# A change to a kernel

A Trainium2 kernel in Tile. Each change is traced through the code before it is run; then its result is given, and at the end why.

## The inputs

From the reference program:

~~~python
D_MODEL = 1024
BATCH = 1
SEQ = 256
DEPTH = 1
SB_HEADS = 8
SB_HEAD_DIM = 64
SB_WIDTH = SB_HEADS * SB_HEAD_DIM
SB_BLOCK = 128
GLA_HEADS = 4
GLA_DK = 64
GLA_DV = 128
GLA_KW = GLA_HEADS * GLA_DK
GLA_VW = GLA_HEADS * GLA_DV
GLA_RANK = 16
GLA_TAU = 16.0
GLA_CHUNK = 64
D_FF = 2816
CONV_WIDTH = 3
EPS = 1e-6
IN_SIZES = (SB_WIDTH, SB_WIDTH, SB_WIDTH,
            GLA_KW, GLA_KW, GLA_VW, GLA_VW,
            GLA_RANK,
            D_MODEL, D_MODEL)
IN_TOTAL = sum(IN_SIZES)
D_POOL = D_MODEL // 2
POOL_WINDOWS = (2, 4, 8, 16)
N_POOL_GROUPS = len(POOL_WINDOWS)
POOL_GROUP_DIM = D_POOL // N_POOL_GROUPS
V_HEAD_DIM = 64
N_HEADS = (D_MODEL // 2) // V_HEAD_DIM
D_ATTN = N_HEADS * V_HEAD_DIM
D_MIX = D_POOL + D_ATTN
QK_NOPE_DIM = 64
QK_ROPE_DIM = 32
QK_DIM = QK_NOPE_DIM + QK_ROPE_DIM
Q_LORA_RANK = D_MODEL // 4
KV_LORA_RANK = D_MODEL // 8
ROPE_THETA = 10000.0
Q_BLOCK = 128
D_IN_PROJ = D_POOL + Q_LORA_RANK + KV_LORA_RANK + QK_ROPE_DIM
N_EXPERTS = 32
def setup_inputs(seed=0):
    out = dict(first_inputs(seed))
    for name, value in second_inputs(seed + 1).items():
        if name != "x":
            out[name + "_2"] = value
    return out
def setup_inputs(seed=0):
    import zlib
    import numpy as np
    out = dict(_drawn_inputs(seed))
    spreads = {}
    factors = {'b_gate': 2.955, 'conv_b': 3.005, 'b_gate_up_2': 8.0, 'b_down_2': 8.0, 'b_router_2': 3.091}
    for name, (base, spread) in spreads.items():
        noise = np.random.default_rng([zlib.crc32(name.encode()), seed]).standard_normal(out[name].shape)
        drawn = base * np.exp(spread * noise) if base else spread * noise
        out[name] = __import__('jax').numpy.asarray(drawn.astype(out[name].dtype))
    for name, factor in factors.items():
        out[name] = (out[name] * factor).astype(out[name].dtype)
    return out
~~~

## The kernel

This version passes the check below. Parts that the changes do not touch are left out, as marked.

~~~python
from contextlib import ExitStack
import numpy as np
import concourse.bass as bass
import concourse.tile as tile
from concourse import mybir
F32 = mybir.dt.float32
F32R = mybir.dt.float32r
BF16 = mybir.dt.bfloat16
I32 = mybir.dt.int32
U32 = mybir.dt.uint32
AF = mybir.ActivationFunctionType
OP = mybir.AluOpType
AX = mybir.AxisListType
PSUM = bass.MemoryType.PSUM
PE = mybir.EngineType.PE
P = 128
T = 256
D = 1024
DC = 8
NF = 22
NE = 32
CAP = 64
EPS = 1e-6
NEG = -1.0e30
RING_A = 3
RING_B = 2
RING_X = 2
RING_C = 4
RING = RING_A + RING_B + RING_X + RING_C
HOT = 16
HOT_FROM = 4
HOT_TO = 30
QSCALE = 96.0 ** -0.5
ALPHA = 1.702
LIMIT = 7.0
VEC = {}
# ... lines 37 to 42 left out
NVEC = _n
CST = {}
# ... lines 45 to 49 left out
NCST = _n
# ... lines 51 to 63 left out
TWO_PI = 6.283185307179586
MAGIC = 12582912.0
PI_LO = 3.1415925
TWO_PI_PARTS = (6.28125, 0.0019350051879882812, 3.0199159795074593e-07)
W_IN_ORDER = (("gqk", 1536), ("gv", 2048), ("sbq", 0), ("sbk", 512), ("sbv", 1024), ("gr", 2560),
# ... lines 69 to 72 left out
    def put(name, v):
        (a, b), m = (CST[name], c) if name in CST else (CS1[name], c1)
        m[:, a:b] = v
    put("suf", np.where(i[:, None] >= i[None, :], -1.0, 0.0))
    same = (i[:, None] // 64) == (i[None, :] // 64)
# ... lines 78 to 155 left out
def build(nc, tc, a, out, dump=lambda name, ap: None, upto=99):
    ctx = ExitStack()
    mm = nc.tensor.matmul
    act = nc.scalar.activation
    vtt = nc.vector.tensor_tensor
    vts = nc.vector.tensor_scalar
    stt = nc.vector.scalar_tensor_tensor
    with ctx:
        enter = ctx.enter_context
        enter(tc.manual_schedule(engines={PE, mybir.EngineType.SP}))
        cp = enter(tc.tile_pool(name="cp", bufs=1))
        ring = [enter(tc.tile_pool(name="ra", bufs=RING_A))] * RING_A
        rx = enter(tc.tile_pool(name="rx", bufs=RING_X))
        aux = enter(tc.tile_pool(name="aux", bufs=4, space=PSUM))
        front = ExitStack()
        fenter = front.enter_context
        mmp = fenter(tc.tile_pool(name="mm", bufs=4, space=PSUM))
        hls = [fenter(tc.tile_pool(name="hl", side="right", bufs=2))] * 2
        fc = fenter(tc.tile_pool(name="fc", side="right", bufs=1))
        rs = fenter(tc.tile_pool(name="rs", side="right", bufs=1))
        phase = ExitStack()
        ctx.push(phase)
        def table(name, after=None):
            phase.close()
            with tc.issue_after(after.ins) if after else ExitStack():
                pre = tc.keep_in_program_order(nc.scalar.preload_act_table_set(name))
            phase.enter_context(tc.issue_after(pre.ins if hasattr(pre, "ins") else pre))
        LNEXP = "natural_log_exp_and_others"
        table(LNEXP)
        def load(pool, name, shape, ap, rows=P):
            t = pool.tile(shape, F32, name=name)
            nc.sync.dma_start(out=t if rows == P else t[0:rows, :], in_=ap)
            return t
        def ring_tile():
            ring.append(ring.pop(0))
            return ring[-1].tile([P, 4096], F32, name="w")
        def wload(ap, n=4096):
            t = ring_tile()
            nc.sync.dma_start(out=t[:, :n], in_=ap)
            return t
# ... lines 196 to 209 left out
        def bank(pool, name):
            return pool.tile([P, 512], F32, name=name)
        xs = ExitStack()
        hl0 = hls[0]
        hls.append(xs.enter_context(tc.tile_pool(name="hx", side="right", bufs=1)))
        def hl_tiles(shape, name=""):
            hls.append(hls.pop(0))
            return [hls[-1].tile(shape, F32R, name=name + n) for n in ("hi", "lo")]
        xhl = rx.tile([P, 4096], F32, name="w")
        halves = [xhl[:, i * 2048:(i + 1) * 2048].rearrange("p (k t) -> p k t", k=DC).bitcast(F32R) for i in range(2)]
        xsq = rx.tile([P, 4096], F32, name="w")
# ... lines 221 to 228 left out
        gf2 = load(cp, "gf2", [P, 2 * DC], a["gf2"])
        cst1 = load(fc, "cst1", [P, NCS1], a["cst1"])
        def vec(name, j=0, n=1):
            s = VEC[name][0]
            return vecs[:, s + j:s + j + n]
        def const(name):
            (s, e), t = (CST[name], cst) if name in CST else (CS1[name], cst1)
            return t[:, s:e]
        def const2(name):
            s, e = CS2[name]
            return cst2[:, s:e]
        ident = const2("ident")
        ones = cp.tile([P, P], F32, name="ones")
        nc.vector.memset(ones, 1.0)
        def rstd(ps, n, name, y=None):
            u = rs.tile([P, T], F32, name="rs_u")
            l = rs.tile([P, T], F32, name="rs_l")
            if y is None:
                y = rs.tile([P, T], F32, name=name)
# ... lines 248 to 255 left out
        def split(src, n, name=""):
            hi, lo = hl_tiles([P, n], name)
            act(hi, src, AF.Copy)
            vtt(lo, src, hi[:].bitcast(F32), op=OP.subtract)
            return hi, lo
        def split3(src, k, n):
            hi, lo = hl_tiles([P, 1024])
            hv = hi[:].rearrange("p (k n) -> p k n", k=k)
            lv = lo[:].rearrange("p (k n) -> p k n", k=k)
            act(hv, src, AF.Copy)
            vtt(lv, src, hv.bitcast(F32), op=OP.subtract)
            return hv, lv
        def unit_b(ps, hv, lv, xh, xl, nk, k0=0, k1=None, start=True):
            ks = range(k0, nk if k1 is None else k1)
            for k in ks:
                mm(ps, hv[:, k, :], xh[:, k, :], start=start and k == 0, stop=False, skip_group_check=True)
                mm(ps, hv[:, k, :], xl[:, k, :], start=False, stop=False, skip_group_check=True)
            for k in ks:
                mm(ps, lv[:, k, :], xh[:, k, :], start=False, stop=k == nk - 1, skip_group_check=True)
# ... lines 275 to 315 left out
        def run(gen):
            for _ in gen:
                pass
        def fill(gens, n):
            for _ in range(n):
                while gens:
                    try:
                        next(gens[0])
                        break
                    except StopIteration:
                        gens.pop(0)
        def colsum(sq, nk, ps, start=True, stop=True):
            for k in range(nk):
                mm(ps, ones, sq[:, k, :], start=start and k == 0, stop=stop and k == nk - 1, skip_group_check=True)
# ... lines 330 to 338 left out
        ap1 = ats.enter_context(tc.tile_pool(name="ap1", side="right", bufs=1))
        tp = ats.enter_context(tc.tile_pool(name="tp", side="right", bufs=2))
        cst = load(ap1, "cst", [P, NCST], a["cst"])
        nones = ap1.tile([P, P], F32R, name="nones")
        suf = ap1.tile([P, P], F32R, name="suf")
# ... lines 344 to 348 left out
        def s2():
            return ap1.tile([P, 512], F32, name="s2", bufs=3)
# ... lines 351 to 353 left out
        gqk = ap1.tile([P, 4, T], F32, name="gqk")
        gq, gk = gqk[:, 0:2, :], gqk[:, 2:4, :]
        vv = ap1.tile([P, 4, 512], F32, name="vv")
        gv, sbv = vv[:, 0:2, :], vv[:, 2:4, :]
        qk = ap1.tile([P, 8, T], F32, name="qk")
        sbq, sbk = qk[:, 0:4, :], qk[:, 4:8, :]
        gr = ap1.tile([P, 4, T], F32, name="gr")
        gates = ap1.tile([P, 16, T], F32, name="gates")
        r0 = rs.tile([P, T], F32, name="r")
        rcol = fc.tile([P, 2], F32, name="rcol")
        r0b = r0[:].unsqueeze(1).to_broadcast([P, 2, T])
        def ev_cols(dst, scale=None):
            def f(j, ps):
                o, i = dst[:, 2 * j:2 * j + 2, :], ps[:].rearrange("p (a t) -> p a t", a=2)
                if scale is None:
                    vtt(o, i, r0b, op=OP.mult)
                else:
                    stt(o, i, scale, r0b, op0=OP.mult, op1=OP.mult)
            return f
        def ev_gqk(j, ps):
            ev_cols((gq, gk)[j], (0.125, None)[j])(0, ps)
        def ev_rows(dst):
            def f(tt, ps):
                act(dst[:, tt, :], ps, AF.Copy, scale=rcol[:, tt:tt + 1])
            return f
        def later(f):
            yield from f()
# ... lines 381 to 388 left out
        wgs = tuple(ap1.tile([P, DC, 16], F32R, name=n) for n in ("wgh", "wgl"))
# ... lines 390 to 393 left out
        gaT = ap1.tile([16, T], F32, name="gaT")
        vtt(gaT, gaps[:16, :T], r0[0:16, :], op=OP.mult)
        rps = bank(aux, "aux")
        for tt in range(2):
# ... lines 398 to 412 left out
        for tt in range(2):
# ... lines 414 to 417 left out
        ls = ap1.tile([P, 2, 256], F32, name="ls")
# ... lines 419 to 429 left out
        cums = ap1.tile([P, 2, 4, 64], F32, name="ls")
# ... lines 431 to 433 left out
        qdki = ap1.tile([P, 4, T], F32, name="qdki")
        qd, ki = qdki[:, 0:2, :], qdki[:, 2:4, :]
        ke = ap1.tile([P, 2, T], F32, name="ke")
        fl = lambda t: (t if isinstance(t, bass.AP) else t[:]).rearrange("p k t -> p (k t)")
        dec = ap1.tile([P, 2, 4], F32, name="dec")
        act(e1, cumf, AF.Exp)
        vtt(fl(qd), fl(gq), e1, op=OP.mult)
        e2 = s2()
        act(e2, cumf, AF.Exp, scale=-1.0)
        vtt(fl(ki), fl(gk), e2, op=OP.mult)
# ... lines 444 to 448 left out
        vtt(fl(ke), fl(gk), e3, op=OP.mult)
        fill(fillers, 2)
        gm = ap1.tile([P, 1, 128], I32, name="gm")
        nc.vector.tensor_copy(gm[:, 0, :], const("glamask"))
        attT = ap1.tile([P, 2, 4, 128], F32, name="attT")
        nc.gpsimd.memset(attT, 0.0)
        kps = bank(aux, "aux")
        for tt in range(2):
# ... lines 457 to 467 left out
        ket = ap1.tile([P, 2, 2, 128], F32, name="ls")
# ... lines 469 to 484 left out
        S = ap1.tile([P, 3, 2, 128], F32, name="S")
# ... lines 486 to 504 left out
        og_s = ap1.tile([P, 2, 2, T], F32, name="gqk")
        gsq = ap1.tile([P, 2, 512], F32, name="attT")
# ... lines 507 to 514 left out
        gl = ap1.tile([P, 2, 512], F32, name="qdki")
# ... lines 516 to 521 left out
        bmask = ap1.tile([P, 128], BF16, name="bmask")
        nc.vector.tensor_copy(bmask, const("sbmask"))
        bid = fc.tile([P, 128], BF16, name="bid")
        nc.vector.tensor_copy(bid, ident)
        sh = ap1.tile([P, 4, T], F32R, name="sh")
        sl = ap1.tile([P, 4, T], F32R, name="sl")
        fill(fillers, 5)
        def sb_z(h):
# ... lines 530 to 537 left out
            l = tp.tile([P, 512], F32, name="t1")[:, :384]
            sp = tp.tile([P, 512], F32, name="t2")[:, :384]
# ... lines 540 to 543 left out
            parts = [ap1.tile([P, 384], F32R, name="sph", bufs=2), tp.tile([P, 512], F32R, name="t3")[:, :384]]
# ... lines 545 to 548 left out
        def sb_c(z, parts):
            for i, sp in enumerate(parts):
                mm(z[:, 0:256], suf, sp[:, 0:256], start=False, stop=False, skip_group_check=True)
                mm(z[:, 128:256], nones, sp[:, 256:384], start=False, stop=False, skip_group_check=True)
                mm(z[:, 256:384], suf, sp[:, 256:384], start=False, stop=i == 1, skip_group_check=True)
            w = tp.tile([P, 512], F32, name="t3")[:, :384]
            sb_step.append(act(w, z[:, :384], AF.Exp))
            return w
        def sb_o(h, w, ops):
            o = ops[(h % 2) * 64:(h % 2) * 64 + 64, 0:256]
            mm(o, sbv[:, 0, h * 64:(h + 1) * 64], w[:, 0:256], start=True, stop=False, skip_group_check=True)
            mm(o[:, 128:256], sbv[:, 1, h * 64:(h + 1) * 64], w[:, 256:384], start=False, stop=True,
               skip_group_check=True)
        def sb():
            for p in range(4):
                zz = [sb_z(2 * p + i) for i in range(2)]
                yield
                ww = [sb_c(*v) for v in zz]
                yield
                o = bank(mmp, "mm")
                for i in range(2):
                    sb_o(2 * p + i, ww[i], o)
                act(sh[:, p, :], o[:, :T], AF.Copy)
                vtt(sl[:, p, :], o[:, :T], sh[:, p, :].bitcast(F32), op=OP.subtract)
                yield
        gh = ap1.tile([P, 4, T], F32R, name="gqk")
        glo = ap1.tile([P, 4, T], F32R, name="attT")
        def gla_gate(h):
            sg = s2()[:, 0:T]
            act(sg, gr[:, h, :], AF.Exp, scale=-1.0)
            nc.gpsimd.tensor_scalar(sg, sg, 1.0, None, op0=OP.add)
            nc.vector.reciprocal(sg, sg)
            nc.gpsimd.tensor_tensor(gr[:, h, :], gr[:, h, :], sg, op=OP.mult)
            o = gl[:, h % 2, (h // 2) * 256:(h // 2 + 1) * 256]
            stt(o, o, vec("gla_norm", h), gr[:, h, :], op0=OP.mult, op1=OP.mult)
            act(gh[:, h, :], o, AF.Copy)
            vtt(glo[:, h, :], o, gh[:, h, :].bitcast(F32), op=OP.subtract)
# ... lines 586 to 597 left out
        def branch_split(c2):
            return [split3(v[:, :, c2 * 256:(c2 + 1) * 256], 4, 256) for v in wv[::-1]][::-1]
        first = branch_split(0)
        table("silu_and_others")
        posi = ap1.tile([P, T], I32, name="posi")
        nc.sync.dma_start(out=posi, in_=a["pos"].to_broadcast([P, T]))
        rope = const("rope")
        cs = fc.tile([P, T], F32, name="cs")
# ... lines 606 to 620 left out
        bg2 = fc.tile([P, 16], F32, name="bg2")
        vts(bg2, vec("b_gate", 0, 16), 0.5, None, op0=OP.mult)
        dump("ogla", gh.bitcast(F32))
        yh = ap1.tile([P, DC, T], F32R, name="vv")
        yl = ap1.tile([P, DC, T], F32R, name="qk")
        for c2 in range(4):
# ... lines 627 to 634 left out
            ya = tp.tile([P, 512], F32, name="t1")
            yb = tp.tile([P, 512], F32, name="t2")
# ... lines 637 to 647 left out
        xq = tp.tile([P, 2, T], F32, name="t1")
        def ev_out(t0):
            def f(j, ps):
# ... lines 651 to 653 left out
                q = tp.tile([P, 2, T], F32, name="t3")
# ... lines 655 to 670 left out
        def ffn_split(w, i, done=()):
            v = w[:].rearrange("p (k n) -> p k n", k=DC)
            return tuple(zip(*[*done, *[split3(v[:, :, (2 * i + s) * 128:(2 * i + s + 1) * 128], DC, 128)
                                        for s in range(len(done), 2)]]))
# ... lines 675 to 684 left out
        ring.extend([enter(tc.tile_pool(name="rb", side="left", bufs=RING_B))] * RING_B)
        tp = xs.enter_context(tc.tile_pool(name="fp", side="right", bufs=2))
        table("gelu_apprx_tanh_and_others")
        acc = [bank(aux, "aux") for _ in range(4)]
        apad = [tp.tile([P, T + 2], F32, name="apad%d" % i, bufs=1) for i in range(2)]
# ... lines 690 to 692 left out
        def ffn_pair(j, hv, lv):
# ... lines 694 to 698 left out
            g = tp.tile([P, T], F32, name="ffg")
            vtt(g, ps[:, T:2 * T], rf, op=OP.mult)
            b = tp.tile([P, T], F32, name="ffb")
# ... lines 702 to 706 left out
            hi = tp.tile([P, T], F32R, name="ffh", bufs=4)
            lo = tp.tile([P, T], F32R, name="ffl", bufs=4)
# ... lines 709 to 711 left out
        def ffn_out(k, hv, lv, cs=range(8), first=False, last=False):
            hi, lo = actq[k]
            for c in cs:
                o = acc[c // 2][:, (c % 2) * T:(c % 2 + 1) * T]
                w1 = hv[:, c * 128:(c + 1) * 128]
                w2 = lv[:, c * 128:(c + 1) * 128]
                mm(o, w1, hi, start=first and c % 2 == 0, stop=False, skip_group_check=True)
                mm(o, w1, lo, start=False, stop=False, skip_group_check=True)
                mm(o, w2, hi, start=False, stop=last, skip_group_check=True)
# ... lines 721 to 745 left out
        bX = enter(tc.tile_pool(name="bX", side="left", bufs=1))
        bx = ExitStack()
        b2x = bx.enter_context(tc.tile_pool(name="b2x", side="left", bufs=1))
        X = bX.tile([P, DC, T], F32, name="X")
        vh = b2x.tile([P, DC, T], F32R, name="vh")
        vl = b2x.tile([P, DC, T], F32R, name="vl")
        gfa = fc.tile([P, DC], F32, name="gfa")
# ... lines 753 to 761 left out
        for c2 in range(4):
            q = tp.tile([P, 2, 2, T], F32, name="nsq", bufs=2)
# ... lines 764 to 767 left out
            for i in range(2):
                q_ = tp.tile([P, T], F32, name=("ffh", "ffl")[i], bufs=4)
                vtt(q_, q[:, i, 0, :], q[:, i, 1, :], op=OP.add)
                sums.append(q_)
        y12 = b2x.tile([P, 2, T], F32, name="y12")
        r1, r12 = y12[:, 0, :], y12[:, 1, :]
        r12b = r12.unsqueeze(1).to_broadcast([P, 2, T])
        def norms():
# ... lines 776 to 779 left out
            u12 = tp.tile([P, 2, T], F32, name="u12", bufs=1)
            l12 = tp.tile([P, 2, T], F32, name="l12", bufs=1)
# ... lines 782 to 794 left out
        def ev_qkv(j, ps):
            if j == 0:
                vtt(qkv["qkl"][:, 0:2, :], ps[:].rearrange("p (a t) -> p a t", a=2), r12b, op=OP.mult)
            else:
                vtt(qkv["qkl"][:, 2, :], ps[:, 0:T], r12, op=OP.mult)
                vtt(qkv["kr"], ps[0:64, T:2 * T], r12[0:64, :], op=OP.mult)
# ... lines 801 to 807 left out
        b2 = front.enter_context(tc.tile_pool(name="b2", side="right", bufs=1))
        b3x = ExitStack()
        b3 = b3x.enter_context(tc.tile_pool(name="b3", side="right", bufs=1))
# ... lines 811 to 817 left out
        qkl = qkv["qkl"] = b3.tile([P, 3, T], F32, name="qkl")
        krd = b3.tile([P, T], F32, name="kr")
        kr = qkv["kr"] = krd[0:64, :]
        run(head)
        upad = b2.tile([P, 4, T + 16], F32, name="pa")
        nc.gpsimd.memset(upad[:, :, 0:16], 0.0)
        def ev_u(j, ps):
            vtt(upad[:, 2 * j:2 * j + 2, 16:], ps[:].rearrange("p (a t) -> p a t", a=2), r12b, op=OP.mult)
        ufill = [tile_b(w2s[1], DC, vh, vl, ev_u)]
        fill(ufill, 1)
        q2 = b3.tile([P, 3, T], F32, name="diff")
# ... lines 829 to 832 left out
        ra = rb = b3.tile([P, 2, T], F32, name="pt")
# ... lines 834 to 851 left out
        q4 = b2x.tile([P, 8, T], F32, name="vh")
        k4 = b2x.tile([P, 8, T], F32, name="vl")
        for i in range(2):
            nc.vector.tensor_copy(k4[64:128, 4 * i:4 * i + 4, :], krd[64:128, :].unsqueeze(1).to_broadcast([64, 4, T]))
        V = b3.tile([P, 2, 512], F32, name="V")
# ... lines 857 to 874 left out
        for tt in range(2):
# ... lines 876 to 878 left out
        sA = b2.tile([P, 4, T + 16], F32, name="pb")
        sB = b3.tile([P, 4, T + 16], F32, name="pc")
        W = T + 16
# ... lines 882 to 886 left out
        tmp = b3.tile([P, 4, 16], F32, name="ptmp")
        diff = b3.tile([P, 4, T], F32, name="diff")
        yp = b3.tile([P, 4, T], F32, name="pc")
# ... lines 890 to 895 left out
        q3 = b2.tile([P, 4, T], F32, name="pb")
        mh = b2.tile([P, DC, T], F32R, name="wq")
        ml = [b2.tile([P, 4, T], F32R, name=n) for n in ("wkv", "pa")]
# ... lines 899 to 920 left out
        bmla = b3.tile([P, 128], BF16, name="bmla")
        nc.vector.tensor_copy(bmla, const("mlamask"))
        prt = {}
        def mla_s(h):
# ... lines 925 to 929 left out
            mx = b3.tile([P, 2], F32, name="mx", bufs=3)
# ... lines 931 to 933 left out
            if h % 2 == 0:
                prt[0] = b3.tile([P, 2, 384], F32, name=("qkl", "diff")[(h // 2) % 2])
            pr = prt[0][:, h % 2, :]
            sm = b3.tile([P, 2], F32, name="sm", bufs=3)
# ... lines 938 to 943 left out
        def mla_t(h, pr):
            ps = bank(mmp, "mm")
            for i in range(3):
                nc.tensor.transpose(ps[:, i * 128:(i + 1) * 128], pr[:, i * 128:(i + 1) * 128], ident)
            pt = b3.tile([P, 384], F32, name=("pt", "wpool")[h % 2])
            nc.scalar.copy(pt, ps[:, 0:384])
            return pt
        def mla_o(p, pts):
            ops = bank(mmp, "mm")
            for st_ in range(2):
                for i in range(2):
                    h = 2 * p + i
                    o = ops[i * 64:i * 64 + 64, 128 * st_:256]
                    mm(o, V[:, st_, h * 64:(h + 1) * 64], pts[i][:, 256 * st_:256 + 128 * st_], start=st_ == 0,
                       stop=st_ == 1, skip_group_check=True)
            act(q3[:, p, :], ops[:, 0:T], AF.Square)
            act(mh[:, 4 + p, :], ops[:, 0:T], AF.Copy, scale=vec("out_attn", p))
            stt(ml[1][:, p, :], ops[:, 0:T], vec("out_attn", p), mh[:, 4 + p, :].bitcast(F32),
                op0=OP.mult, op1=OP.subtract)
        prs_done = [False]
        def heads():
            prs, pts = {}, {}
            for i in range(8 + 4):
# ... lines 967 to 970 left out
                if 0 <= i - 2 < 8:
                    pts[i - 2] = mla_t(i - 2, prs.pop(i - 2))
                    yield
                if i >= 4 and i % 2 == 0:
                    mla_o((i - 4) // 2, [pts.pop(i - 4), pts.pop(i - 3)])
                    yield
        yb = [[bank(aux, "aux") for _ in range(2)] for _ in range(2)]
        def out_part(half, ys, first):
            for k in range(4):
                kc = 4 * half + k
                hi, lo = split(wo2[half][:, k * 1024:(k + 1) * 1024], 1024)
                for tt in range(2):
                    s_ = slice(tt * 128, (tt + 1) * 128)
                    for nh in range(2):
                        n_ = slice(nh * 512, (nh + 1) * 512)
                        for part in range(3):
                            mm(ys[tt][nh], ml[half][:, k, s_] if part == 1 else mh[:, kc, s_], (hi, hi, lo)[part][:, n_],
                               start=first and k == 0 and part == 0, stop=k == 3 and part == 2, skip_group_check=True)
                    yield
        def residual():
            for tt in range(2):
                for c in range(DC):
                    mm(yb[tt][c // 4][:, (c % 4) * 128:(c % 4 + 1) * 128], X[:, c, tt * 128:(tt + 1) * 128], ident,
                       start=c % 4 == 0, stop=False, skip_group_check=True)
                yield
# ... lines 996 to 1000 left out
        for step, _ in enumerate(hd):
# ... lines 1002 to 1006 left out
            if prs_done[0] and len(wexp) < RING - RING_C - 1:
                bx.close()
                ring[:0] = [enter(tc.tile_pool(name="rc", side="left", bufs=1))]
                wexp.append(eload(len(wexp)))
            if step >= 14:
                fill(outp, 1)
        b3x.close()
        ring[:0] = [enter(tc.tile_pool(name="re", side="left", bufs=1))]
        wexp.append(eload(len(wexp)))
        fill(outp, 99)
        wexp.append(eload(len(wexp)))
        x2m = bX.tile([P, 2, D], F32, name="X")
        x2 = x2m
        for tt in range(2):
            for nh in range(2):
                nc.scalar.copy(x2[:, tt, nh * 512:(nh + 1) * 512], yb[tt][nh])
        ya = [[bank(aux, "aux") for _ in range(2)] for _ in range(2)]
        op1 = out_part(1, ya, True)
# ... lines 1025 to 1027 left out
        for tt in range(2):
# ... lines 1029 to 1032 left out
        rt_ = b2.tile([P, 2], F32, name="rt_")
        ssq = bX.tile([P, 2, 2], F32, name="ssq")
# ... lines 1035 to 1037 left out
        for tt in range(2):
            for nh in range(2):
                n_ = slice(nh * 512, (nh + 1) * 512)
                stt(x2m[:, tt, n_], ya[tt][nh], rt_[:, tt:tt + 1], x2[:, tt, n_], op0=OP.mult, op1=OP.add)
                act(q3[:, 2 * tt:2 * tt + 2, :].rearrange("p a t -> p (a t)"), x2m[:, tt, n_], AF.Square,
                    accum_out=ssq[:, tt, nh:nh + 1])
        dump("x2", x2m)
        front.close()
        ring[:0] = [enter(tc.tile_pool(name="rd", side="left", bufs=RING_C - 2))] * (RING_C - 2)
        mo = enter(tc.tile_pool(name="mo", side="right", bufs=1))
        rt = ExitStack()
        rp = rt.enter_context(tc.tile_pool(name="rp", side="right", bufs=1))
        pgu = enter(tc.tile_pool(name="pgu", bufs=1, space=PSUM))
        pg = enter(tc.tile_pool(name="pg", bufs=2, space=PSUM))
        while len(wexp) < RING - 2:
            wexp.append(eload(len(wexp)))
        bgs = load(rp, "bgs", [P, 1024], a["bgu"])
        while len(wexp) < RING:
            wexp.append(eload(len(wexp)))
        rm, tr_u, tr_l = (mo.tile([P, 2], F32, name=n) for n in ("rm", "tr_u", "tr_l"))
        vtt(tr_u, ssq[:, :, 0], ssq[:, :, 1], op=OP.add)
        vts(tr_u, tr_u, 1.0 / D, EPS, op0=OP.mult, op1=OP.add)
        act(tr_l, tr_u, AF.Ln)
        act(rm, tr_l, AF.Exp, scale=-0.5)
        vtt(tr_l, rm, rm, op=OP.mult)
        vtt(tr_l, tr_l, tr_u, op=OP.mult)
        vts(tr_l, tr_l, -0.5, 1.5, op0=OP.mult, op1=OP.add)
        vtt(rm, rm, tr_l, op=OP.mult)
        hT = mo.tile([P, 2, DC, 128], F32, name="xl")
        banks = [bank(pg, "tr"), bank(pg, "tr"), bank(pgu, "g"), bank(pgu, "u")]
        for tt in range(2):
            for nh in range(2):
                ps = banks[2 * tt + nh]
                for j in range(4):
                    nc.tensor.transpose(ps[:, j * 128:(j + 1) * 128],
                                        x2m[:, tt, nh * 512 + j * 128:nh * 512 + (j + 1) * 128], ident)
                o = hT[:, tt, 4 * nh:4 * nh + 4, :].rearrange("p a b -> p (a b)")
                (nc.scalar.copy if nh == 0 else nc.vector.tensor_copy)(o, ps)
        y = [[bank(aux, "aux") for _ in range(2)] for _ in range(2)]
        def y_init(tt, nh):
            mm(y[tt][nh], ident, x2m[:, tt, nh * 512:(nh + 1) * 512], start=True, stop=False, skip_group_check=True)
        lt = bank(pg, "tr")
        for tt in range(2):
            for c in range(DC):
                q = 32 * (c % 4)
                mm(lt[q:q + 32, tt * 128:(tt + 1) * 128], wr[:, c, :], hT[:, tt, c, :], start=c < 4, stop=c >= 4,
                   skip_group_check=True)
        lts = rp.tile([P, T], F32, name="lts")
        nc.vector.tensor_copy(lts, lt[:, 0:T])
        y_init(0, 0)
        lps = bank(pg, "tr")
        for tt in range(2):
            mm(lps[:, tt * NE:(tt + 1) * NE], lts[:, tt * 128:(tt + 1) * 128], const2("sel"), start=True, stop=True)
        y_init(0, 1)
        lg = rp.tile([P, 2, NE], F32, name="lg")
        mx = rp.tile([P, 2, 8], F32, name="rmx")
        ix = rp.tile([P, 2, 8], U32, name="rix")
        ixf = rp.tile([P, 2, 4], F32, name="rixf")
        g4 = rp.tile([P, 2, 4], F32, name="g4")
        gs = rp.tile([P, 2], F32, name="gs")
        for tt in range(2):
            stt(lg[:, tt, :], lps[:, tt * NE:(tt + 1) * NE], rm[:, tt:tt + 1], br, op0=OP.mult, op1=OP.add)
            nc.vector.max(mx[:, tt, :], lg[:, tt, :])
            nc.vector.max_index(ix[:, tt, :], mx[:, tt, :], lg[:, tt, :])
        dump("lg", lg)
        nc.vector.tensor_copy(ixf, ix[:, :, 0:4])
        oh = rp.tile([P, 8, NE], F32, name="roh")
        og = rp.tile([P, 8, NE], F32, name="rog")
        flat8 = lambda t: t[:].rearrange("p a b -> p (a b)").unsqueeze(2).to_broadcast([P, 8, NE])
        vtt(oh, const2("iota32").unsqueeze(1).to_broadcast([P, 8, NE]), flat8(ixf), op=OP.is_equal)
        M = rp.tile([P, 2, NE], F32, name="M")
        G = mo.tile([P, 2, NE], F32, name="G")
        nc.vector.tensor_reduce(M, oh[:].rearrange("p (t k) e -> p t e k", t=2), axis=AX.X, op=OP.add)
        xn = [mo.tile([P, 2, D], F32R, name=n) for n in ("xh", "xl")]
        for tt in range(2):
            act(xn[0][:, tt, :], x2m[:, tt, :], AF.Copy, scale=rm[:, tt:tt + 1])
        ps = bank(pgu, "g")
        uex = const2("uex")
        mm(ps[:, 0:64], uex, M[:].rearrange("p a e -> p (a e)"), start=True, stop=False, skip_group_check=True)
        mm(ps[:, 32:64], ones, M[:, 0, :], start=False, stop=True, skip_group_check=True)
        y_init(1, 0)
        y_init(1, 1)
        tot = bank(pgu, "u")
        for tt in range(2):
            mm(tot[:, 0:32], ones, M[:, tt, :], start=tt == 0, stop=tt == 1)
        pos = mo.tile([P, 2, NE], F32, name="pos1")
        stt(pos[:].rearrange("p a e -> p (a e)"), ps[:, 0:64], 1.0, M[:].rearrange("p a e -> p (a e)"),
            op0=OP.add, op1=OP.mult)
        iota = const2("iota")
        def onehots(es, scale, name, block=0, pool=None, ts=nc.gpsimd.tensor_scalar, pos=None):
            pos = placed if pos is None else pos
            t = (pool or wk).tile([P, 2, len(es) * CAP], F32 if scale else F32R, name=name)
            for i, e in enumerate(es):
                for tt in range(2):
                    o, r = t[:, tt, i * CAP:(i + 1) * CAP], iota[:, block * CAP:(block + 1) * CAP]
                    if scale:
                        ts(o, r, pos[:, tt, e:e + 1], scale(e, tt), op0=OP.is_equal, op1=OP.mult)
                    else:
                        made[0] = ts(o, r, pos[:, tt, e:e + 1], None, op0=OP.is_equal)
            return t
        def gcol(e, tt):
            return placed[:, 5 + tt, e:e + 1]
        def gcol_own(e, tt):
            return G[:, tt, e:e + 1]
        made = [None]
        first_oh = onehots([0, 1], None, "oh", pool=mo, ts=vts, pos=pos)
        room_x = bX.tile([P, 2 * D], F32, name="X")
        rooms = {"xg": room_x[:, 0:D], "ds": room_x[:, D:2 * D]}
        xg = rooms["xg"].rearrange("p (k n) -> p k n", k=DC)
        rest_of = ExitStack()
        rest_of.enter_context(tc.issue_after(made[0].ins))
        for tt in range(2):
            stt(xn[1][:, tt, :], x2m[:, tt, :], rm[:, tt:tt + 1], xn[0][:, tt, :].bitcast(F32), op0=OP.mult, op1=OP.subtract)
        first_ps = [bank(pg, "tr") for _ in range(2)]
        for part in range(2):
            for b in range(2):
                for j in range(4):
                    c = b * 4 + j
                    for tt in range(2):
                        mm(first_ps[b][:, j * 128:(j + 1) * 128], xn[part][:, tt, c * 128:(c + 1) * 128],
                           first_oh[:, tt, :], start=part == 0 and j == 0 and tt == 0,
                           stop=part == 1 and j == 3 and tt == 1, skip_group_check=True)
                if part:
                    cs_ = slice(b * 4, b * 4 + 4)
                    evac1 = vtt(xg[:, cs_, :], first_ps[b][:].rearrange("p (a b) -> p a b", a=4),
                                gf2[:, cs_].unsqueeze(2).to_broadcast([P, 4, 128]), op=OP.mult)
        rest_of.close()
        bgu = mo.tile([P, 2, 512], F32R, name="bgu")
        bgf = bgu[:].rearrange("p a n -> p (a n)")
        act(bgf, bgs, AF.Copy)
        rest_of.enter_context(tc.issue_after(evac1.ins))
        nc.gpsimd.tensor_tensor(bgf[64:128, :], bgs[64:128, :], bgf[64:128, :].bitcast(F32), op=OP.subtract)
        for tt in range(2):
            vts(g4[:, tt, :], mx[:, tt, 0:4], mx[:, tt, 0:1], None, op0=OP.subtract)
            act(g4[:, tt, :], g4[:, tt, :], AF.Exp, accum_out=gs[:, tt:tt + 1])
        nc.vector.reciprocal(gs, gs)
        vtt(g4, g4, gs[:].unsqueeze(2).to_broadcast([P, 2, 4]), op=OP.mult)
        vtt(og, oh, flat8(g4), op=OP.mult)
        nc.vector.tensor_reduce(G, og[:].rearrange("p (t k) e -> p t e k", t=2), axis=AX.X, op=OP.add)
        cnt = rp.tile([P, NE], F32, name="cnt")
        cm = rp.tile([P, 8], F32, name="cm")
        ci = rp.tile([P, 8], U32, name="ci")
        cif = rp.tile([P, 1], F32, name="cif")
        em = rp.tile([P, 1, NE], F32, name="em")
        emi = rp.tile([P, 1, NE], I32, name="emi")
        stt(cnt, tot[:, 0:32], 1.0, const2("swap"), op0=OP.add, op1=OP.mult)
        nc.vector.max(cm, cnt)
        nc.vector.max_index(ci, cm, cnt)
        nc.vector.tensor_copy(cif, ci[:, 0:1])
        vts(em[:, 0, :], const2("iota32"), cif[:, 0:1], None, op0=OP.is_equal)
        nc.vector.tensor_copy(emi, em)
        tabx = rp.tile([P, 1024], F32, name="bgs")
        tab, tabm = (tabx[:, i * 512:i * 512 + 7 * NE].rearrange("p (a e) -> p a e", e=NE) for i in range(2))
        nc.gpsimd.tensor_copy(tab[:, 0:2, :], pos)
        nc.gpsimd.tensor_copy(tab[:, 2:4, :], const2("selb").rearrange("p (a e) -> p a e", a=2))
        nc.gpsimd.tensor_copy(tab[:, 4, :], const2("iota32"))
        nc.gpsimd.tensor_copy(tab[:, 5:7, :], G)
        tabs = rp.tile([P, 7], F32, name="tabs")
        placed = mo.tile([P, 7, NE], F32, name="placed")
        nc.vector.tensor_copy(placed, tab)
        vtt(tabm, tab, em[:].to_broadcast([P, 7, NE]), op=OP.mult)
        nc.vector.tensor_reduce(tabs, tabm, axis=AX.X, op=OP.add)
        nc.vector.copy_predicated(placed, emi[:].to_broadcast([P, 7, NE]), tab[:, :, HOT:HOT + 1].to_broadcast([P, 7, NE]))
        nc.vector.tensor_copy(placed[:, :, HOT], tabs)
        selb = mo.tile([P, 2, NE], F32R, name="selb")
        nc.vector.tensor_copy(selb, placed[:, 2:4, :])
        idp = mo.tile([1, NE], I32, name="idp")
        nc.vector.tensor_copy(idp, placed[0:1, 4, :])
        who_at.append(idp)
        cf = rp.tile([1, 3, NE], F32, name="cf")
        over = rp.tile([1, 8], F32, name="over")
        word = mo.tile([1, 8], I32, name="word")
        for b in range(3):
            stt(cf[:, b, :], tot[0:1, 0:32], float((b + 1) * CAP), const2("pow2")[0:1, :], op0=OP.is_gt, op1=OP.mult)
        vtt(em[0:1, 0, :], em[0:1, 0, :], cf[:, 0, :], op=OP.mult)
        vtt(cf[:, 0, :], cf[:, 0, :], em[0:1, 0, :], op=OP.subtract)
        nc.vector.tensor_reduce(over[:, 0:6], cf[:].rearrange("p b (h e) -> p (b h) e", h=2), axis=AX.X, op=OP.add)
        nc.vector.tensor_reduce(over[:, 6:7], over[:, 0:6], axis=AX.X, op=OP.add)
        nc.vector.tensor_copy(over[:, 7:8], over[:, 6:7])
        nc.vector.tensor_copy(word, over)
        rest_of.close()
        rt.close()
        wk = enter(tc.tile_pool(name="wk", side="right", bufs=1))
        def gather(xg, oh, n, part):
            per = 512 // n
            ps = bank(pg, "tr")
            for j in range(per):
                c = part * per + j
                for i in range(4):
                    mm(ps[:, j * n:(j + 1) * n], xn[i // 2][:, i % 2, c * 128:(c + 1) * 128], oh[:, i % 2, :],
                       start=i == 0, stop=i == 3)
            cs_ = slice(part * per, (part + 1) * per)
            vtt(xg[:, cs_, :], ps[:].rearrange("p (a b) -> p a b", a=per),
                gf2[:, cs_].unsqueeze(2).to_broadcast([P, per, n]), op=OP.mult)
        def scatter(og, ot):
            ops = bank(pg, "tr")
            for tt in range(2):
                nc.tensor.transpose(ops[:, tt * 128:(tt + 1) * 128], og[:, tt, :], ident)
            nc.scalar.copy(ot, ops[:, 0:T])
        def picked(sel):
            t = wk.tile([P, 2 * CAP], F32R, name="pick", bufs=2)
            nc.gpsimd.tensor_copy(t[:].rearrange("p (a n) -> p a n", a=2), sel.to_broadcast([P, 2, CAP]))
            return t
        def hidden(e, xg, wg, wu, um, late=False, own=False):
            gu = [bank(pgu, "g"), bank(pgu, "u")]
            pick = picked(const2("selb").rearrange("p (a e) -> p a e", a=2)[:, :, e:e + 1] if own or late else selb[:, :, e:e + 1])
            for i, ws in enumerate((wg, wu)):
                if not late:
                    mm(gu[i], pick, bgu[:, i, :], start=True, stop=False, skip_group_check=True)
                for k in range(DC):
                    if late and k == DC - 1:
                        mm(gu[i], pick, bgu[:, i, :], start=False, stop=False, skip_group_check=True)
                    for hf in range(2):
                        mm(gu[i][hf * 64:hf * 64 + 64, :], xg[:, k, :],
                           ws[k // 4][:, (k % 4) * D + hf * 512:(k % 4) * D + (hf + 1) * 512],
                           start=late and k == 0, stop=k == DC - 1, skip_group_check=True)
                t = wk.tile([P, 512], F32, name="sg")
                if i == 0:
# ... lines 1256 to 1261 left out
        def turn(um, at=None):
            ps = bank(pg, "tr")
            for j in range(4):
                nc.tensor.transpose(ps[:, j * 128:(j + 1) * 128], um[:, j * 128:(j + 1) * 128], ident)
            if at is None:
                at = wk.tile([P, 4, 2, CAP], F32, name="sg")
            nc.scalar.copy(at[:], ps[:].rearrange("p (a b c) -> p a b c", a=4, b=2))
            return at
        def down(at, wd):
            ps = bank(pg, "tr")
            for k in range(DC):
                for dh in range(2):
                    mm(ps[dh * 64:dh * 64 + 64, :], at[:, k % 4, k // 4, :],
                       wd[k // 4][:, (k % 4) * D + dh * 512:(k % 4) * D + (dh + 1) * 512],
                       start=k == 0, stop=k == DC - 1, skip_group_check=True)
            return ps
        def down_half(at, wdh):
            ps = bank(pg, "tr")
            for k in range(DC):
                for c in range(2):
                    mm(ps[c * 64:c * 64 + 64, 0:256], at[:, k % 4, k // 4, :],
                       wdh[:, k * 512 + c * 256:k * 512 + (c + 1) * 256], start=k == 0, stop=k == DC - 1,
                       skip_group_check=True)
            return ps
        def over_if(e, block):
            w = words[2 * (block - 1) + e // 16]
            return tc.If(((w >> (e % 16)) & 1) > 0, preferred_fallthrough_block=False)
        def over_hidden(e, wg, wu, room, block, own=False):
            xg_ = room[:, 0:512].rearrange("p (k n) -> p k n", k=DC)
            gather(xg_, onehots([e], None, "oh1", block, pos=pos if own else None), CAP, 0)
            hidden(e, xg_, wg, wu, room[:, 512:1024], own=own)
        def over_down(e, wd, room, block, own=False):
            ot_, um_ = room[:, 0:T], room[:, 512:1024]
            scatter(onehots([e, e], gcol_own if own else gcol, "og", block, pos=pos if own else None), ot_)
            at_ = turn(um_)
            if e == NE - 1:
                for dh in range(2):
                    ps = down_half(at_, wd[dh])
                    for c in range(2):
                        nc.scalar.copy(um_[0:64, c * 256:(c + 1) * 256], ps[c * 64:c * 64 + 64, 0:256])
                    for tt in range(2):
                        mm(y[tt][dh], ot_[0:64, tt * 128:(tt + 1) * 128], um_[0:64, :], start=False, stop=False,
                           skip_group_check=True)
                return
            nc.scalar.copy(um_, down(at_, wd))
            for tt in range(2):
                for dh in range(2):
                    r_ = slice(dh * 64, dh * 64 + 64)
                    mm(y[tt][dh], ot_[r_, tt * 128:(tt + 1) * 128], um_[r_, :], start=False, stop=False,
                       skip_group_check=True)
        def over_rest(e, wx, room, block):
            with over_if(e, block):
                for i in range(4):
                    nc.scalar.dma_start(out=wx[i], in_=a["wexp"][e, i])
                over_hidden(e, wx[0:2], wx[2:4], room, block, own=True)
                for i in range(2):
                    nc.scalar.dma_start(out=wx[i], in_=a["wexp"][e, 4 + i])
                over_down(e, wx[0:2], room, block, own=True)
        def combine(ot, ds, tt, rows=slice(0, 128), halves=(0, 1)):
            for dh in halves:
                mm(y[tt][dh], ot[rows, tt * 128:(tt + 1) * 128], ds[rows, dh * 512:(dh + 1) * 512], start=False,
                   stop=False, skip_group_check=True)
        def xg_tile():
            return rooms["xg"].rearrange("p (k n) -> p k n", k=DC)
        def ot_tile():
            return wk.tile([P, T], F32, name="ot", bufs=2)
# ... lines 1328 to 1332 left out
        LAST = 6 * NE - 8
        for e in range(NE - 2):
# ... lines 1335 to 1338 left out
            um = wk.tile([P, 512], F32, name="um")
            if odd:
                oh = onehots([e + 1, e + 2], None, "oh", pool=mo)
            hidden(e, xg[:, :, odd * CAP:(odd + 1) * CAP], wg, wu, um,
                   late=e == 0)
            if e == 0:
                ps = bank(pg, "tr")
                for tt in range(2):
                    nc.tensor.transpose(ps[0:NE, tt * 128:(tt + 1) * 128], G[:, tt, :], ident)
# ... lines 1348 to 1389 left out
        um = wk.tile([P, 512], F32, name="um")
# ... lines 1391 to 1401 left out
        um = wk.tile([P, 512], F32, name="um")
# ... lines 1403 to 1420 left out
        ss = mo.tile([P, 2, 2], F32, name="ss")
        junk = wk.tile([P, 512], F32, name="um")
# ... lines 1423 to 1428 left out
        for tt in range(2):
# ... lines 1430 to 1432 left out
        for tt in range(2):
            combine(ot, ds, tt, halves=(1,))
        u, b, r, l = (mo.tile([P, 2], F32, name=n) for n in ("fin_u", "fin_b", "fin_r", "fin_l"))
        vts(b, ss[:, :, 0], 1.0 / D, EPS, op0=OP.mult, op1=OP.add)
        for tt in range(2):
# ... lines 1438 to 1446 left out
        for tt in range(2):
# ... lines 1448 to 1451 left out
def kernel(**inputs):
    import concourse.bacc as _bacc
    from concourse.bass_utils import run_bass_kernel_spmd as _run
    nc = _bacc.Bacc("TRN2", target_bir_lowering=False, num_devices=1, dynamic_dma_scratch_size=1024)
    arrays = layout(inputs)
    a = {k: nc.dram_tensor("in_" + k, v.shape, mybir.dt.from_np(v.dtype), kind="ExternalInput").ap()
         for k, v in arrays.items()}
    out = nc.dram_tensor("out_0", (1, T, D), F32, kind="ExternalOutput").ap()
    with tile.TileContext(nc) as tc:
        build(nc, tc, a, out)
    r = _run(nc, [{"in_" + k: v for k, v in arrays.items()}], core_ids=[0])
    return r.results[0]["out_0"]
~~~

## The check

Each version is built for the chip and then run in the instruction-level simulator with its race detector on. The run must end, and the outputs must be finite and agree with the reference within bounds. A version can fail by a data race, a semaphore race, a deadlock, NaN or inf, wrong values, a read of memory that it has not written, or a refusal by the build. The simulator fills memory that was never written with NaN and refuses most reads of bytes that still belong to an earlier tile. Tile gives a tile its slot at its first write; tiles of one tag take their slots in the order in which the code first writes them, while other ready work may be reordered; a deadlock over slots is found when the kernel is built. The race detector takes semaphore waits and drains, with what follows from them, as order. Queue order serves between TensorE's matmuls and transposes, except in the row-tile case below; on another engine it does not order a compute instruction's write after an earlier compute instruction's read, whatever the distance. It also counts as data races, when nothing orders them, two engines on one PSUM bank and 32-partition quadrant, reads included; two matmuls from different row tiles of one tiling mode into one bank and quadrant; and two Pool instructions in which different Q7 cores both read or both write the same 16 partitions, the cores being counted from each operand's start partition. A wait on an engine's compute instruction covers its earlier compute instructions. Most reads of SBUF or PSUM bytes last written under another tensor's name are refused, padding included.

## Change 1, to the kernel above

~~~diff
--- before.py
+++ after.py
@@ -1084,10 +1084,10 @@
                    skip_group_check=True)
         lts = rp.tile([P, T], F32, name="lts")
         nc.vector.tensor_copy(lts, lt[:, 0:T])
+        lps = bank(pg, "tr")
+        for tt in range(2):
+            mm(lps[:, tt * NE:(tt + 1) * NE], lts[:, tt * 128:(tt + 1) * 128], const2("sel"), start=True, stop=True)
         y_init(0, 0)
-        lps = bank(pg, "tr")
-        for tt in range(2):
-            mm(lps[:, tt * NE:(tt + 1) * NE], lts[:, tt * 128:(tt + 1) * 128], const2("sel"), start=True, stop=True)
         y_init(0, 1)
         lg = rp.tile([P, 2, NE], F32, name="lg")
         mx = rp.tile([P, 2, 8], F32, name="rmx")
@@ -1145,28 +1145,37 @@
         rooms = {"xg": room_x[:, 0:D], "ds": room_x[:, D:2 * D]}
         xg = rooms["xg"].rearrange("p (k n) -> p k n", k=DC)
         rest_of = ExitStack()
-        rest_of.enter_context(tc.issue_after(made[0].ins))
-        for tt in range(2):
-            stt(xn[1][:, tt, :], x2m[:, tt, :], rm[:, tt:tt + 1], xn[0][:, tt, :].bitcast(F32), op0=OP.mult, op1=OP.subtract)
+        after = made[0].ins
         first_ps = [bank(pg, "tr") for _ in range(2)]
-        for part in range(2):
-            for b in range(2):
-                for j in range(4):
-                    c = b * 4 + j
-                    for tt in range(2):
-                        mm(first_ps[b][:, j * 128:(j + 1) * 128], xn[part][:, tt, c * 128:(c + 1) * 128],
-                           first_oh[:, tt, :], start=part == 0 and j == 0 and tt == 0,
-                           stop=part == 1 and j == 3 and tt == 1, skip_group_check=True)
-                if part:
-                    cs_ = slice(b * 4, b * 4 + 4)
-                    evac1 = vtt(xg[:, cs_, :], first_ps[b][:].rearrange("p (a b) -> p a b", a=4),
-                                gf2[:, cs_].unsqueeze(2).to_broadcast([P, 4, 128]), op=OP.mult)
-        rest_of.close()
+        def rows_lo(tt):
+            with tc.issue_after(after):
+                return stt(xn[1][:, tt, :], x2m[:, tt, :], rm[:, tt:tt + 1], xn[0][:, tt, :].bitcast(F32),
+                           op0=OP.mult, op1=OP.subtract)
+        def first_gather(part, tt, b):
+            for j in range(4):
+                c = b * 4 + j
+                mm(first_ps[b][:, j * 128:(j + 1) * 128], xn[part][:, tt, c * 128:(c + 1) * 128], first_oh[:, tt, :],
+                   start=part == 0 and j == 0 and tt == 0, stop=part == 1 and j == 3 and tt == 1, skip_group_check=True)
+        def first_evac(b):
+            cs_ = slice(b * 4, b * 4 + 4)
+            with tc.issue_after(after):
+                return vtt(xg[:, cs_, :], first_ps[b][:].rearrange("p (a b) -> p a b", a=4),
+                           gf2[:, cs_].unsqueeze(2).to_broadcast([P, 4, 128]), op=OP.mult)
+        for b in range(2):
+            for tt in range(2):
+                first_gather(0, tt, b)
+        after = rows_lo(0).ins
+        for b in range(2):
+            first_gather(1, 0, b)
+        after = rows_lo(1).ins
+        for b in range(2):
+            first_gather(1, 1, b)
+            evac1 = first_evac(b)
         bgu = mo.tile([P, 2, 512], F32R, name="bgu")
         bgf = bgu[:].rearrange("p a n -> p (a n)")
         act(bgf, bgs, AF.Copy)
         rest_of.enter_context(tc.issue_after(evac1.ins))
-        nc.gpsimd.tensor_tensor(bgf[64:128, :], bgs[64:128, :], bgf[64:128, :].bitcast(F32), op=OP.subtract)
+        vtt(bgf[64:128, :], bgs[64:128, :], bgf[64:128, :].bitcast(F32), op=OP.subtract)
         for tt in range(2):
             vts(g4[:, tt, :], mx[:, tt, 0:4], mx[:, tt, 0:1], None, op0=OP.subtract)
             act(g4[:, tt, :], g4[:, tt, :], AF.Exp, accum_out=gs[:, tt:tt + 1])
@@ -1188,10 +1197,10 @@
         nc.vector.tensor_copy(emi, em)
         tabx = rp.tile([P, 1024], F32, name="bgs")
         tab, tabm = (tabx[:, i * 512:i * 512 + 7 * NE].rearrange("p (a e) -> p a e", e=NE) for i in range(2))
-        nc.gpsimd.tensor_copy(tab[:, 0:2, :], pos)
-        nc.gpsimd.tensor_copy(tab[:, 2:4, :], const2("selb").rearrange("p (a e) -> p a e", a=2))
-        nc.gpsimd.tensor_copy(tab[:, 4, :], const2("iota32"))
-        nc.gpsimd.tensor_copy(tab[:, 5:7, :], G)
+        nc.scalar.copy(tab[:, 0:2, :], pos)
+        nc.scalar.copy(tab[:, 2:4, :], const2("selb").rearrange("p (a e) -> p a e", a=2))
+        nc.scalar.copy(tab[:, 4, :], const2("iota32"))
+        nc.scalar.copy(tab[:, 5:7, :], G)
         tabs = rp.tile([P, 7], F32, name="tabs")
         placed = mo.tile([P, 7, NE], F32, name="placed")
         nc.vector.tensor_copy(placed, tab)
~~~

### Trace

1. The diff, in order.
 - Hunk 1: the two `lps` matmuls (pool `pg`, tag "tr") now come before `y_init(0, 0)`, which writes `y[0][0]` in `aux`.
 - Hunk 2a: `rest_of` no longer holds `issue_after(made[0].ins)`. A name `after` and helpers `rows_lo`, `first_gather` and `first_evac` replace the loops over `xn[1]`, `first_ps` and `xg`.
 - Hunk 2b: the low-part subtract on `bgf[64:128, :]` moves from Pool to VectorE.
 - Hunk 3: four copies into `tab` (tag "bgs" of `rp`) move from Pool to ScalarE.

2. Hunk 1: can the swapped PE order close a slot cycle? PE is under `manual_schedule`, so its order is the program's.
 - First writes of tag "tr", two slots: `banks[0]`, `banks[1]`, `lt`, `lps`, `first_ps[0]`, `first_ps[1]`. This sequence is the same before and after.
 - `lps` takes the slot of `banks[1]`, which a copy into `hT` frees. The `lt` matmuls read `hT`, so that copy is already behind them.
 - The `lps` matmuls wait for `lts`, a VectorE copy of `lt`. That copy needs only the sixteen `lt` matmuls, all earlier on PE.
 - `y_init(0, 0)` needs an aux slot, freed by evacuations of `ya`, and `x2m`, which those evacuations wrote. Nothing feeding `lts` or `lps` needs `y`.
 - The aux first writes stay [0][0], [0][1], [1][0], [1][1]. No cycle arises, and the flags within each bank are unchanged.

3. Hunk 2a, the name `after`. Which value does each helper see?
 - It is a local of `build`, read when a helper is called. `table` has its own parameter of that name.
 - `rows_lo(0)` sees `made[0].ins`, the last one-hot on VectorE, since `first_oh` was made with `ts=vts`.
 - `rows_lo(1)` sees the first `stt`; both `first_evac` calls see the second `stt`.
 - Both helpers return the instruction, so `.ins` exists as it does for `made[0]` and `evac1`.
 - Every edge points forward on VectorE: one-hot, low rows 0, low rows 1, evacuations. It is a chain, not a loop.

4. Accumulation flags in `first_ps`, run by hand.
 - First call (part 0, tt 0, b 0): j=0 has start True and clears the bits of bank 0 over four quadrants. It writes columns 0:128.
 - j=1, 2, 3 have start False and find clear bits in 128:512, so they overwrite.
 - (0, 1, 0): start False at every j, bits set, so it adds. Bank 1 then gets the same two calls, with its own start at j=0, tt 0.
 - Middle: (1, 0, 0) and (1, 0, 1) add to set bits. Could a start recur there? It requires `part == 0`, so no.
 - Last: (1, 1, 0), then (1, 1, 1), with stop at j=3. Each column block gets four products: hi and lo for both token tiles, the same four as before.
 - Only the order of the adds differs, a rounding-level change in fp32. Router logits come from `lt` and `lps`, so expert choice is untouched.

5. Overlap of evacuation and gather. `first_evac(0)` may run while PE does `first_gather(1, 1, 1)`. VectorE reads `first_ps[0]` and PE writes `first_ps[1]`. Both are live, so they sit in different banks. The Trainium skill's PSUM page reports pairs on different banks as clean. `first_evac(0)` itself depends on (1, 1, 0), the last writer of bank 0.

6. Who has written `xn[1]` before PE reads it? `first_gather(1, 0, b)` reads `xn[1][:, 0, c*128:(c+1)*128]`, and `rows_lo(0)` wrote all of row 0, D wide. `first_gather(1, 1, b)` reads row 1 after `rows_lo(1)`. Tile inserts both waits from the access history. `rows_lo(1)` writes a half that the tt 0 matmuls do not read.
 - Tag "xl", one slot: `hT` was there. Its only printed readers are the `lt` matmuls, ahead of `lps` on PE. VectorE's `rows_lo(0)` must wait for their release, and they do not depend on it.

7. `room_x` takes `x2m`'s slot (tag "X", `bX`, one slot). Its first write is `first_evac(0)`, and `x2m` has to be finished with by then.
 - Readers of `x2m`: the `hT` transposes, the four `y_init` matmuls, the ScalarE scale into `xn[0]`, and both `rows_lo`.
 - All are traced before `first_evac(0)`; its wait on `x2m`'s release covers them. Had an evacuation been placed between the two `rows_lo` calls and `after` set to it, VectorE would have met a cycle. The code runs `rows_lo(1)` first, and the evacuations come in the next loop.
 - Both tiles hold 2048 fp32 per partition, so the size is unchanged.

8. The removed `rest_of.close()`: is a context left open or entered twice? `rest_of` stays empty until `issue_after(evac1.ins)` is entered, and the later `rest_of.close()` before `rt.close()` ends it. `evac1` is the b=1 evacuation. `act(bgf, bgs, AF.Copy)` is outside the context in both versions.

9. Hunk 2b. The operands are `bgf[64:128, :]` out as F32R, `bgs[64:128, :]` and `bgf[64:128, :]` as fp32, all 64x1024.
 - Both SBUF inputs start at partition 64, the same quadrant, so the hang condition in the Trainium skill's VectorE page (inputs starting in different quadrants) is not met.
 - `bgf` is both input and output element for element, and `tensor_tensor` has no 2-port mode that would read ahead in halves.
 - It depends on the ScalarE write of all of `bgf` and on the load of `bgs`. The new edge after `evac1` asks nothing of PE beyond the gather; `bgu`'s printed PE readers are in `hidden`, later. Result: source minus rounded high part, same as before.

10. Hunk 3. Are the ScalarE copies legal, and is `tab` free?
 - Shapes: [P, 2, 32] from `pos`, [P, 2, 32] from "selb", [P, 32] from "iota32", [P, 2, 32] from `G`. All are fp32 SBUF, which ScalarE reads and writes; `copy` already takes whole tiles in this kernel.
 - Columns written: 0:2, 2:4, 4 and 5:7, all seven, so `placed` and `tabm` read no unwritten bytes.
 - `tabx` reuses the slot of `bgs`, whose readers are the ScalarE copy into `bgf` and step 9's subtract. The first copy waits for both. The subtract waits for `evac1` and needs no `tab`. `G` comes from the VectorE reduce, which needs only `g4`, whose `Exp` reads no `tab`.
 - Could ScalarE block on itself? The `Exp` ops on `g4` are traced before the copies and need `mx`, not `tab`. Even with a copy scheduled ahead, its wait is on the subtract, which does not need `g4`.
 - Values: positions and expert numbers are small integers, the copies are fp32 to fp32, and Copy is in every table set. `idp` is therefore exact, and gates pass unchanged.
 - The readers `placed` and `tabm` on VectorE get cross-engine waits.

11. Lines left out include `hidden`'s tail and parts of the expert loop; none of them is altered, and they meet the same tensors with the same contents.

12. Weighing. The riskiest access is `first_evac(0)`, writing over `x2m`'s bytes and draining one bank while PE fills the other. It is closed by `after = rows_lo(1).ins` standing before the last loop, and by `first_ps` holding two separate banks. The engine moves use legal operands and their slot waits are acyclic. The forecast is a pass, with a small residue for scheduling details out of view.

Verdict before the run: it passes the check (chance of passing: 91 in 100).

### Result

The version passed the check. It also gave the right result on a Trainium2 chip.

## Why change 1 passed

A near version deadlocked:

~~~text
DeadlockException: Deadlock detected!
Tile bgs_5533 (needed by I-5535, InstTensorCopy from kernel.py::1204) is waiting for a slot of tag 'bgs' (without tag= or offset=, a tile's tag is its name) of pool 'rp' (bufs=1); all of that tag's slots are held by bgs_5361.
Tile X_5469 (needed by I-5499, InstTensorTensor from kernel.py::1163) is waiting for a slot of tag 'X' (without tag= or offset=, a tile's tag is its name) of pool 'bX' (bufs=1); all of that tag's slots are held by X_5244.
If the tiles on a line above must be live at the same time, raise bufs= for their tag or give some of them another tag.
  line 1472, in kernel: with tile.TileContext(nc) as tc:
~~~

From that version to this one:

~~~diff
--- before.py
+++ after.py
@@ -1148,8 +1148,7 @@
         after = made[0].ins
         first_ps = [bank(pg, "tr") for _ in range(2)]
-        def rows_lo(tt, b):
-            c_ = slice(b * 512, (b + 1) * 512)
+        def rows_lo(tt):
             with tc.issue_after(after):
-                return stt(xn[1][:, tt, c_], x2m[:, tt, c_], rm[:, tt:tt + 1], xn[0][:, tt, c_].bitcast(F32),
+                return stt(xn[1][:, tt, :], x2m[:, tt, :], rm[:, tt:tt + 1], xn[0][:, tt, :].bitcast(F32),
                            op0=OP.mult, op1=OP.subtract)
         def first_gather(part, tt, b):
@@ -1166,13 +1165,11 @@
             for tt in range(2):
                 first_gather(0, tt, b)
-        for tt in range(2):
-            after = rows_lo(tt, 0).ins
-            first_gather(1, tt, 0)
-        after = rows_lo(0, 1).ins
-        after = first_evac(0).ins
-        after = rows_lo(1, 1).ins
-        for tt in range(2):
-            first_gather(1, tt, 1)
-        evac1 = first_evac(1)
+        after = rows_lo(0).ins
+        for b in range(2):
+            first_gather(1, 0, b)
+        after = rows_lo(1).ins
+        for b in range(2):
+            first_gather(1, 1, b)
+            evac1 = first_evac(b)
         bgu = mo.tile([P, 2, 512], F32R, name="bgu")
         bgf = bgu[:].rearrange("p a n -> p (a n)")
~~~

The easiest place to break is the handover of tag "X" in `bX`, which the message gives as `bufs=1`. `room_x` gets its slot at its first write, `first_evac(0)`, so every reader of `x2m` must be able to finish without that write. Here `after = rows_lo(1).ins` stands before the loop that calls `first_evac(b)`. Both low-part `stt` therefore precede the evacuation, and the `issue_after` edges and the slot wait point the same way.

The near version split the low part by column half and ran `after = first_evac(0).ins` before `after = rows_lo(1, 1).ins`. That `stt` reads `x2m`, yet its edge made it issue after `first_evac(0)`, which needed the slot `x2m` still held. This is a cycle. The message names it: `X_5469`, needed by I-5499, waits for the slot held by `X_5244`. It does not name the reader; `rows_lo(1, 1)` is the likely one by the code.

The "bgs" line likely follows: the subtract reading `bgs` is issued after `evac1`, which could never run, so `bgs_5361` kept its slot.

The rule, that a one-slot tag is handed over only when the old tile's readers can finish without the new write, comes from the code and the message.

The trace in hindsight. Step 7 decided it: it closed the slot handover by the line that matters and foresaw the cycle that an evacuation between the low-part calls, with `after` set to it, would cause. Three statements are false. Step 4 says "Only the order of the adds differs, a rounding-level change in fp32", but each element of `first_ps` gets its four products in the same order in both versions (high part of token tile 0, high part of 1, low part of 0, low part of 1); only the interleaving between columns and banks changes, so no rounding change follows from it. Step 7's list "Readers of `x2m`" omits the four `AF.Square` activations that fill `ssq` and the four `stt` that read it through `x2`; all come earlier, so its conclusion stands. Step 10 says the reduce for `G` "needs only `g4`"; it reads `og`, built from `oh` and `g4`, neither of which needs `tab`, so no cycle follows. The result settles the doubts about the `lps` order, the split gather and the engine moves. Step 11 rests on left-out lines.

To carry over. When reordering work around a tile that reuses a one-slot tag, list every reader of the old tile and check that no explicit issue edge puts one of them after the new tile's first write.
